# A change to a kernel

A Trainium2 kernel in raw Bass. Each change is traced through the code before it is run; then its result is given, and at the end why.

## The inputs

From the reference program:

~~~python
D_MODEL = 1024
BATCH = 1
SEQ = 512
DEPTH = 1
MIX_WIDTH = D_MODEL
N_BRANCH = 3
CONV_A_K = 3
CONF_K = 31
CHUNK = 128
SGU_HEADS = 8
SGU_HEAD_DIM = MIX_WIDTH // SGU_HEADS
D_FF = 4 * D_MODEL
EPS = 1e-6
IN_COLS = 3 * MIX_WIDTH + 2 * MIX_WIDTH + 2 * MIX_WIDTH + N_BRANCH * D_MODEL
SPLITS = tuple(int(s) for s in np.cumsum([MIX_WIDTH] * 7 + [D_MODEL] * 2))
kernel_name = "hybrid_conv_sgu_gated_block"
_drawn_inputs = setup_inputs
def setup_inputs(seed: int = 0) -> dict:
    key = jax.random.key(seed)
    ks = jax.random.split(key, 24)
    n = jax.random.normal
    f32 = jnp.float32
    def gain(k, shape):
        return 1.0 + 0.05 * n(k, shape, f32)
    return {
        "x": n(ks[0], (BATCH, SEQ, D_MODEL), f32),
        "norm_mix_pre": gain(ks[1], (DEPTH, D_MODEL)),
        "norm_mix_post": gain(ks[2], (DEPTH, D_MODEL)),
        "norm_ffn_pre": gain(ks[3], (DEPTH, D_MODEL)),
        "norm_ffn_post": gain(ks[4], (DEPTH, D_MODEL)),
        "w_in": n(ks[5], (DEPTH, D_MODEL, IN_COLS), f32) * D_MODEL ** -0.5,
        "conv_a_w": n(ks[6], (DEPTH, CONV_A_K, MIX_WIDTH), f32) * CONV_A_K ** -0.5,
        "conf_dw_w": n(ks[7], (DEPTH, CONF_K, MIX_WIDTH), f32) * CONF_K ** -0.5,
        "conf_dw_b": 0.02 * n(ks[8], (DEPTH, MIX_WIDTH), f32),
        "conf_ln_g": gain(ks[9], (DEPTH, MIX_WIDTH)),
        "conf_ln_b": 0.02 * n(ks[10], (DEPTH, MIX_WIDTH), f32),
        "sgu_ln_g": gain(ks[11], (DEPTH, MIX_WIDTH)),
        "sgu_ln_b": 0.02 * n(ks[12], (DEPTH, MIX_WIDTH), f32),
        "sgu_ws": n(ks[13], (DEPTH, SGU_HEADS, CHUNK, CHUNK), f32) * CHUNK ** -0.5,
        "sgu_b": 1.0 + 0.1 * n(ks[14], (DEPTH, SGU_HEADS, CHUNK), f32),
        "w_branch": n(ks[15], (DEPTH, N_BRANCH, MIX_WIDTH, D_MODEL), f32) * MIX_WIDTH ** -0.5,
        "w_out": n(ks[16], (DEPTH, D_MODEL, D_MODEL), f32) * D_MODEL ** -0.5,
        "w_ff1": n(ks[17], (DEPTH, D_MODEL, D_FF), f32) * D_MODEL ** -0.5,
        "w_ff2": n(ks[18], (DEPTH, D_FF, D_MODEL), f32) * D_FF ** -0.5,
    }
def setup_inputs(seed=0):
    import zlib
    import numpy as np
    out = dict(_drawn_inputs(seed))
    spreads = {}
    factors = {'conf_dw_b': 4.471,
     'conf_ln_g': 2.931,
     'conf_ln_b': 8.0,
     'sgu_ln_g': 4.687,
     'sgu_ln_b': 8.0}
    for name, (base, spread) in spreads.items():
        noise = np.random.default_rng([zlib.crc32(name.encode()), seed]).standard_normal(out[name].shape)
        drawn = base * np.exp(spread * noise) if base else spread * noise
        out[name] = __import__('jax').numpy.asarray(drawn.astype(out[name].dtype))
    for name, factor in factors.items():
        out[name] = (out[name] * factor).astype(out[name].dtype)
    return out
~~~

## The kernel

This version passes the check below. Parts that the changes do not touch are left out, as marked.

~~~python
from contextlib import ExitStack
import concourse.bass as bass
from concourse import mybir
F32 = mybir.dt.float32
F32R = mybir.dt.float32r
ALU = mybir.AluOpType
ACT = mybir.ActivationFunctionType
P = 128
D = 1024
SEQ = 512
KT = D // P
CH = SEQ // P
# ... lines 13 to 16 left out
QUARTERS = 4
# ... lines 18 to 20 left out
RING = 4
RAW = 2
WARM = 9
FIRST = 1 + 2 * P
X_LOADS = ((0,), (1,), (2, 3), (4, 5), (6, 7))
SUMSQ_BEFORE = {0: (0, 1), 1: (2, 3)}
NORMED_BEHIND = {3: (0, 1, 2, 3), 4: (4, 5, 6, 7)}
COL_A = 0
COL_CONF = COL_A + CONV_A
COL_CONF_B = COL_CONF + CONF_K
COL_LN_G = COL_CONF_B + 1
# ... lines 32 to 34 left out
COLS = COL_SGU_B + 1
ROW_MIX_POST, ROW_FFN_PRE, ROW_FFN_POST = range(3)
U_V = 0
# ... lines 38 to 48 stand in the diff
BLOCK_UNITS = KT
SET_OF = {1: "11", 2: "12", 4: "22", 5: "22-21", 3: "21+12-11-22", 6: "21-22-11", 7: "11-21"}
X_DONE = {"11": 4, "12": 4, "22": 7, "22-21": 8, "21+12-11-22": 9, "21-22-11": 10, "11-21": 11}
H_ORDER = ("22", "22-21", "11", "12", "21+12-11-22", "21-22-11", "11-21")
H_SLOT = {"22": 4, "22-21": 0, "11-21": 0, "11": 1, "21-22-11": 1, "12": 2, "21+12-11-22": 3}
PLAIN = {1: (0, 0), 2: (1, 0), 3: (1, 1)}
ADDED = {6: (1, 1), 4: (1, 0)}
MADE = (5, 7)
MADE_OF = {5: ((0, 0), (0, 1)), 7: ((1, 1), (0, 1))}
MADE_UNITS = 2 * len(MADE)
SUM_BYTES = 8192
MATRICES = 2 * QUARTERS
# ... lines 61 to 74 left out
    _, f, product, h = piece_of(u)
# ... lines 76 to 78 left out
def ff_loads(u):
    many = sum(is_loaded(v) for v in earlier_in_slot(u)) + 1
    return 16 * (U_FF // RAW + many if ff_slot(u) < RAW else many)
def sums_in_slot(u):
    return 16 * (sum(by_dma(v) for v in earlier_in_slot(u)) + 1)
def block_at(f, block):
    k_half, n_half = block
# ... lines 86 to 92 stand in the diff
    return 6 if product == 2 else up_bank(q, product)
ON_TOP_OF = {6: 1, 7: 6, 4: 7, 3: 5}
ADDS = {1: (1, 0, 1), 2: (1, 0, 1), 5: (0, 1, -1), 3: (1, 1, -1), 6: (1, 1, -1), 7: (0, 1, -1), 4: (0, 0, 1)}
# ... lines 96 to 117 left out
class Count:
    def __init__(self, first, i=None, per=0):
        self.first, self.i, self.per = first, i, per
    def plus(self, n):
        return Count(self.first + n, self.i, self.per)
    def times(self, n, more=0):
        here = n * self.first + more
        return here if self.i is None else self.i * (n * self.per) + here
    @property
    def ring(self):
        return self.first % RING
    @property
    def raw(self):
        return self.first % RAW
    def loads(self):
        here = 16 * (self.first // RAW + 1)
# ... lines 134 to 140 stand in the diff
        def sb(name, shape, dt=F32):
            place[name] = -(-nc.sbuf_base // 32) * 32
            return ctx.enter_context(nc.sbuf_tensor(name, shape, dt))
        def over(name, shape, first, skip=0, dt=F32):
            return nc.alloc_sbuf_tensor_at(name, shape, dt, offset=place[first] + 4 * skip)
        def sem(name):
            return ctx.enter_context(nc.semaphore(name))
        raw = sb("raw", [P, RAW, D])
        w_hi = sb("w_hi", [P, RING, D], F32R)
        w_lo = sb("w_lo", [P, RING, D], F32R)
        b_hi = sb("b_hi", [P, KT, SEQ], F32R)
        b_lo = sb("b_lo", [P, KT, SEQ], F32R)
        a_hi = sb("a_hi", [P, KT, SEQ], F32R)
        a_lo = sb("a_lo", [P, KT, SEQ], F32R)
        c_hi = sb("c_hi", [P, KT, SEQ], F32R)
        c_lo = sb("c_lo", [P, KT, SEQ], F32R)
        wide = sb("wide", [P, CH * D])
        by_token = wide[:, :].rearrange("p (c n) -> p c n", c=CH)
        merged = wide[:, :].rearrange("p (k t) -> p k t", k=KT)
        glu = sb("glu", [P, KT, PAD + SEQ])
        glu_flat = glu[:, :, :].rearrange("p k t -> p (k t)")
        row = [glu_flat[:, n * D:(n + 1) * D] for n in range(3)]
        weighted = glu_flat[:, 3 * D:4 * D]
        nrm = glu_flat[:, 0:KT * SEQ].rearrange("p (k t) -> p k t", k=KT)
        xt_all = glu_flat[:, 0:KT * (SEQ + 1)].rearrange("p (k t) -> p k t", k=KT)
        xt = xt_all[:, :, 1:]
        conf_flat = sb("conf", [P, KT * SEQ])
        conf = conf_flat[:, :].rearrange("p (k t) -> p k t", k=KT)
# ... lines 169 to 176 left out
        y_a = sb("y_a", [P, SEQ])
# ... lines 178 to 193 left out
        ps = ctx.enter_context(nc.psum_tensor("ps", [P, 8, 512], F32))
# ... lines 195 to 202 left out
        def set_over(name, first, skip=0, many=4):
            return over(name, [P, many, CH, HALF_T], first, skip * D, dt=F32R)
# ... lines 205 to 209 left out
        for n, name in enumerate(("11", "12", "22", "11-21")):
            xs_hi[name], xs_lo[name] = x_plain_hi[:, n], x_plain_lo[:, n]
        for n, name in enumerate(("22-21", "21-22-11", "21+12-11-22")):
            xs_hi[name], xs_lo[name] = x_diff_hi[:, n], x_diff_lo[:, n]
        hs_hi, hs_lo = {}, {}
        for name, n in H_SLOT.items():
# ... lines 216 to 221 stand in the diff
        h_of = {"22": plain("h22", "duo"), "21": plain("h21", "y_a"), "11": plain("h11", "conf", 0),
                "12": plain("h12", "conf", 1)}
        back = over("back", [P, CH, D], "b_hi")
        end = over("end", [P, 4, D], "b_lo")
        end_row = end[:, 0, :]
# ... lines 227 to 232 stand in the diff
        x_again = sem("x_again")
        table_ready = sem("table_ready")
        first_loaded = sem("first_loaded")
# ... lines 236 to 245 left out
        rows_again = sem("rows_again")
# ... lines 247 to 249 left out
        w_lo_ready = sem("w_lo_ready")
        unit_done = sem("unit_done")
# ... lines 252 to 289 left out
        gated = sem("gated")
        merged_ready = sem("merged_ready")
        merged_hi = sem("merged_hi")
        merged_lo = sem("merged_lo")
# ... lines 294 to 307 left out
        y_c_lo = sem("y_c_lo")
# ... lines 309 to 336 left out
        block = ctx.enter_context(nc.Block())
        @block.sync
        def _(sp):
            def load(unit, slot):
                sp.dma_start(raw[:, slot, :], units_d[unit]).then_inc(raw_loaded[slot], 16)
            def x_load(c):
                sp.dma_start(resid[:, c, :], x_d[c * P:(c + 1) * P, :]).then_inc(x_loaded[c], 16)
            def xt_load(n):
                ks = X_LOADS[n]
# ... lines 346 to 352 left out
            for u in range(RAW, 3 * RAW):
                sp.wait_ge(w_lo_ready, u - RAW + 1)
                load(u, u % RAW)
                if u == RAW:
                    xt_load(4)
                elif u < 2 * RAW + 1:
                    for c in range(CH // 2):
                        x_load(CH // 2 * (u - RAW - 1) + c)
# ... lines 361 to 370 stand in the diff
                    slot = ff_slot(u)
                    if earlier_in_slot(u):
                        sp.wait_ge(w_lo_ready, earlier_in_slot(u)[-1] + 1)
                    elif slot < 2:
                        sp.wait_ge(w_lo_ready, u - RAW + 1)
                    elif slot < 4:
                        sp.wait_ge(spatial_done, KT)
                        sp.wait_ge(a_step, 3 * KT)
# ... lines 379 to 385 stand in the diff
                        sp.wait_ge(mixed_kept[CH - 2 + h], 16)
                        sp.wait_ge(sumsq_ready, 4 * CH)
                    if product in MADE:
                        src = made_d[(2 * q + f) * MADE_UNITS + 2 * MADE.index(product) + h]
                    else:
                        src = units_d[block_of(u, PLAIN[product])]
                    sp.dma_start(slots[slot], src).then_inc(raw_loaded[slot], 16)
            ff_load(0, UP, 1)
            ff_load(0, UP, 2)
            for product in MADE:
                sp.wait_ge(made[product], 16 * MATRICES)
# ... lines 397 to 436 left out
        def _(pool):
# ... lines 438 to 446 left out
            def inverse_rms(n, column, second=None):
                nonlocal steps
                pool.wait_ge(sumsq_ready, max(column, second or 0) + 1)
                other = 0.0 if second is None else sumsq[:, second:second + 1]
# ... lines 451 to 458 left out
            def load_spatial(j, slot):
                pool.dma_start(ws_raw[:, slot, :], ws_d[j]).then_inc(spatial_loaded[slot], 16)
                pool.dma_start(bs_row[:, slot, :],
                               bs_d[j:j + 1, :].to_broadcast([P, P])).then_inc(spatial_loaded[slot], 16)
            def load_sums(j, slot):
                pool.dma_start(sum_row[:, slot, :],
                               col_sums_d[j:j + 1, :].to_broadcast([P, P])).then_inc(spatial_loaded[slot], 16)
            def second_block(m, product):
# ... lines 467 to 476 stand in the diff
                                        compare_op=ALU.is_ge, fill=0.0, base=0, pattern=[[1, P]],
                                        channel_multiplier=-1).then_inc(ws_masked, 1)
# ... lines 479 to 487 left out
            nc.gpsimd.tensor_scalar(v_rstd[:, 0, :], mv[:, :, 1], 1.0, EPS, ALU.mult,
                                    ALU.add).then_inc(v_rstd_ready, 1)
# ... lines 490 to 492 left out
            for j in range(KT):
                if j >= 2:
                    pool.wait_ge(s_step, 3 * (j - 1))
                    load_spatial(j, j % 2)
                    load_sums(j, j % 2)
# ... lines 498 to 507 stand in the diff
                    nc.gpsimd.tensor_copy(u_act[:, :], conf[:, j, :]).then_inc(chan_sum, 1)
                else:
                    pool.wait_ge(chan_sum, j)
                    nc.gpsimd.tensor_tensor(u_act[:, :], u_act[:, :], conf[:, j, :],
                                            ALU.add).then_inc(chan_sum, 1)
            for j in range(1, KT):
# ... lines 514 to 516 left out
                nc.gpsimd.tensor_tensor(nrm[:, 0, :], nrm[:, 0, :], nrm[:, j, :],
                                        ALU.add).then_inc(sq_sum, 1)
# ... lines 519 to 521 left out
            def add_block(q, f, product, halves=(0, 1)):
                for h in halves:
                    u = ff_unit(q, f, product, h)
                    slot = ff_slot(u)
# ... lines 526 to 542 left out
        def _(act):
            def copy_hi(dst, src, scale=1.0):
                return nc.scalar.activation(dst, src, ACT.Copy, scale=scale)
            def split_hi(u, into=None, free=True):
                act.wait_ge(raw_loaded[u.raw], u.loads())
                if free and u.first >= RING:
                    act.wait_ge(unit_done, u.times(1, 1 - RING))
                copy_hi(w_hi[:, u.ring, :] if into is None else into,
                        raw[:, u.raw, :]).then_inc(w_hi_ready, 1)
# ... lines 552 to 561 left out
            def after(u):
                act.wait_ge(unit_done, u.times(1, 1))
# ... lines 564 to 571 left out
            def gain_hi(n):
                act.wait_ge(xt_loaded[n], 16)
                for k in X_LOADS[n]:
                    nc.scalar.activation(c_hi[:, k, :], xt[:, k, :], ACT.Copy,
                                         scale=xt_all[:, k, 0:1]).then_inc(gained_hi, 1)
            act.wait_ge(first_loaded, 16)
            nc.scalar.activation(c_hi[:, 0, 0:2 * P], xt[:, 0, 0:2 * P], ACT.Copy,
                                 scale=xt_all[:, 0, 0:1]).then_inc(first_hi, 1)
            act.wait_ge(xt_loaded[0], 16)
            nc.scalar.activation(c_hi[:, 0, 2 * P:], xt[:, 0, 2 * P:], ACT.Copy,
                                 scale=xt_all[:, 0, 0:1]).then_inc(gained_hi, 1)
            act.wait_ge(raw_loaded[0], 16)
            copy_hi(w_hi[:, 0, HALF:], raw[:, 0, HALF:]).then_inc(w_hi_ready, 1)
            gain_hi(1)
            for n in range(1, CH):
                gain_hi(n + 1)
                split_hi(Count(n))
            def xn_hi(ks):
# ... lines 590 to 595 stand in the diff
                for c in SUMSQ_BEFORE.get(n, ()):
                    act.wait_ge(x_loaded[c], 16)
                    if c == 0:
# ... lines 599 to 603 left out
                if n == CH - 2:
                    act.wait_ge(rstd_spread, 1)
                    nc.scalar.activation(row_rstd[:, :], ps[:, 2 * CH - 1, :], ACT.Copy).then_inc(row_rstd_ready, 1)
                split_hi(u.plus(RING))
                if n == 2 * CH - 2:
                    act.wait_ge(ws_turned, 1)
                    nc.scalar.activation(sum_by_head, ps[0:KT, CH - 1, 0:P], ACT.Copy).then_inc(sums_copied, 1)
# ... lines 611 to 613 left out
                if n % CH == CH - 1:
                    half = n // CH
                    for c in range(CH):
                        act.wait_ge(rstd_ready, c + 1)
                        nc.scalar.activation(by_token[:, c, half * HALF:(half + 1) * HALF],
# ... lines 619 to 625 stand in the diff
                              ).then_inc(first_copied[f], 16)
            def mix_tile(u, j, b):
                tile = j.times(1)
# ... lines 629 to 631 left out
                after(u)
                if j.first:
                    act.wait_ge(glu_ready, j.times(1))
                nc.scalar.activation(th, ps[:, 0, :], ACT.Tanh, scale=0.5).then_inc(th_ready, 1)
# ... lines 636 to 640 left out
                nc.scalar.activation(conf[:, tile, :], glu[:, tile, 0:SEQ], ACT.Identity,
                                     bias=cols[:, tile, COL_CONF_B:COL_CONF_B + 1],
                                     scale=cols[:, tile, COL_CONF:COL_CONF + 1]
# ... lines 644 to 680 left out
            def gate(u, n, b):
                after(u)
                if n.first >= 2:
                    act.wait_ge(gated, n.times(1, -1))
                nc.scalar.activation(duo[:, b, :], ps[:, 2 * b, :], ACT.Tanh,
                                     scale=0.5).then_inc(gate_ready, 1)
                split_hi(u.plus(RING))
            def behind_branch(u):
                after(u.plus(1))
                split_hi(u.plus(1 + RING))
            for b in range(2):
                gate(Count(U_GATE + 2 * b), Count(b), b)
                behind_branch(Count(U_GATE + 2 * b))
            with act.Fori(0, KT // 2 - 1) as i:
                for b in range(2):
# ... lines 696 to 701 stand in the diff
                if j in (2, 3):
                    for t in range(4 * (j - 2), 4 * (j - 1)):
                        act.wait_ge(centred, t + 1)
                        nc.scalar.activation(nrm[:, t, :], conf[:, t, :], ACT.Square).then_inc(squared, 1)
# ... lines 706 to 708 left out
                if j == 4:
                    act.wait_ge(sq_sum, KT - 1)
                    act.wait_ge(stat_done, 1)
                    copy_hi(stat_hi[:, :], nrm[:, 0, :]).then_inc(stat_hi_ready, 1)
                behind_branch(u)
                if j == 0:
                    act.wait_ge(chan_sum, KT)
                    copy_hi(stat_hi[:, :], u_act[:, :]).then_inc(stat_hi_ready, 1)
                for t in SILU_TILES.get(j, ()):
                    act.wait_ge(scaled, t + 1)
                    nc.scalar.activation(nrm[:, t, :], conf[:, t, :], ACT.Identity,
                                         bias=cols[:, t, COL_LN_B:COL_LN_B + 1],
                                         scale=cols[:, t, COL_LN_G:COL_LN_G + 1]).then_inc(affine, 1)
                    act.wait_ge(affine, t + 1)
                    nc.scalar.activation(conf[:, t, :], nrm[:, t, :], ACT.Tanh,
                                         scale=0.5).then_inc(silu_th, 1)
# ... lines 725 to 743 stand in the diff
                for n in units:
                    act.wait_ge(unit_done, U_OUT + n + 1)
                    ff_hi(U_FF + n, free=False)
            def part(c):
                return slice(c % 2 * P, (c % 2 + 1) * P)
            def x_turned(c):
                for g in range(2):
                    act.wait_ge(turned, 2 * c + g + 1)
                    src = ps[:, 2 * c + g, :].rearrange("p (k t) -> p k t", k=CH)
                    if c < 2:
                        name = ("11", "12")[g]
                        dst = x_of[name][:, :, part(c)]
# ... lines 756 to 903 left out
        def _(dve):
            def lo(dst, src, hi, scale=None):
                if scale is None:
                    return nc.vector.tensor_tensor(dst, src, hi, ALU.subtract)
                return nc.vector.scalar_tensor_tensor(out=dst, in0=src, scalar=scale, in1=hi,
                                                      op0=ALU.mult, op1=ALU.subtract)
            def split_lo(u, into=None, hi=None):
                dve.wait_ge(w_hi_ready, u.times(1, 1))
                lo(w_lo[:, u.ring, :] if into is None else into, raw[:, u.raw, :],
                   w_hi[:, u.ring, :] if hi is None else hi).then_inc(w_lo_ready, 1)
# ... lines 914 to 917 left out
            def after(u):
                dve.wait_ge(unit_done, u.times(1, 1))
# ... lines 920 to 941 left out
            for n in range(2 * CH):
# ... lines 943 to 955 left out
                for k in ks:
                    dve.wait_ge(act_hi_ready, k + 1)
                    lo(a_lo[:, k, :], xt[:, k, :], a_hi[:, k, :]).then_inc(act_lo_ready, 1)
# ... lines 959 to 962 left out
            nc.vector.tensor_scalar(taps, taps, 0.5, None, ALU.mult).then_inc(cols_scaled, 1)
            statistics(1)
            dve.wait_ge(bn_ready, 2 * CH)
            for c in range(CH):
                nc.vector.bn_aggr(mv[:, c, :], bn[:, c, :, :]).then_inc(bn_ready, 1)
            dve.wait_ge(v_rstd_ready, 2)
# ... lines 969 to 974 stand in the diff
            def conf_taps(tile, first, many, before):
                for n in range(many):
# ... lines 977 to 979 left out
                    nc.vector.scalar_tensor_tensor(
                        out=conf[:, tile, :], in0=glu[:, tile, k:k + SEQ],
                        scalar=cols[:, tile, COL_CONF + k:COL_CONF + k + 1], in1=conf[:, tile, :],
                        op0=ALU.mult, op1=ALU.add).then_inc(conf_tap, 1)
# ... lines 984 to 1064 left out
            def add_branch(u, n, j, b, first=False):
                after(u.plus(1))
                dve.wait_ge(gate_ready, n.times(1, 1))
                into = merged[:, j.times(1), :] if first else y_a[:, :]
                if not first and n.first > KT:
                    dve.wait_ge(merged_ready, n.times(1, -KT))
                nc.vector.scalar_tensor_tensor(out=into, in0=duo[:, b, :], scalar=1.0,
                                               in1=ps[:, 2 * b + 1, :], op0=ALU.add,
                                               op1=ALU.mult).then_inc(gated, 1)
                if not first:
                    dve.wait_ge(gated, n.times(1, 1))
                    nc.vector.tensor_tensor(merged[:, j.times(1), :], merged[:, j.times(1), :],
                                            y_a[:, :], ALU.add).then_inc(merged_ready, 1)
# ... lines 1078 to 1091 left out
            for j in range(KT):
# ... lines 1093 to 1114 left out
                if j == 0:
                    dve.wait_ge(stat_hi_ready, 1)
                    lo(stat_lo[:, :], u_act[:, :], stat_hi[:, :]).then_inc(stat_lo_ready, 1)
                for t in SILU_TILES.get(j, ()):
                    dve.wait_ge(silu_th, t + 1)
                    nc.vector.scalar_tensor_tensor(out=nrm[:, t, :], in0=conf[:, t, :], scalar=1.0,
                                                   in1=nrm[:, t, :], op0=ALU.add,
                                                   op1=ALU.mult).then_inc(silu, 1)
# ... lines 1123 to 1139 stand in the diff
                return slice(c % 2 * P, (c % 2 + 1) * P)
            def x_lo(name, done, at=slice(0, HALF_T)):
                dve.wait_ge(x_hi_ready, done)
                lo(xs_lo[name][:, :, at], x_of[name][:, :, at], xs_hi[name][:, :, at]).then_inc(x_lo_ready, 1)
            def x_turned(c):
# ... lines 1145 to 1148 left out
                src = ps[:, 2 * c + 1, :].rearrange("p (k t) -> p k t", k=CH)
# ... lines 1150 to 1369 left out
        def _(pe):
# ... lines 1371 to 1377 left out
            def ready(u):
                pe.wait_ge(w_lo_ready, u.times(1, 1))
            def channel_unit(u, hi, low, bank, before_tile=None):
                ready(u)
                for k in range(KT):
                    if before_tile:
                        before_tile(k)
                    w = slice(k * P, (k + 1) * P)
                    mm = products(bank, w_hi[:, u.ring, w], w_lo[:, u.ring, w], hi[:, k, :], low[:, k, :],
                                  k == 0, k == KT - 1)
                mm.then_inc(unit_done, 1)
# ... lines 1389 to 1491 left out
            def pair(u, hi, low, b, whole=None):
                channel_unit(u, a_hi, a_lo, 2 * b)
                if whole is not None:
                    pe.wait_ge(whole, KT)
                channel_unit(u.plus(1), hi, low, 2 * b + 1)
# ... lines 1497 to 1504 left out
            for j in range(KT):
                u = Count(U_GATE + 2 * KT + 2 * j)
                channel_unit(u, a_hi, a_lo, 2 * (j % 2))
                if j == 2:
                    statistic(0)
                pe.wait_ge(y_s_lo, KT)
# ... lines 1511 to 1523 stand in the diff
                        turn(c, c, 2 * c)
            resident_products(U_OUT, c_hi, c_lo, a_hi, a_lo,
                              lambda piece: pe.wait_ge(merged_lo, 2 * piece + 2), turn_between)
            def on(product):
                return product in ON_TOP_OF
            def up_unit(q, product, h, between=None):
# ... lines 1530 to 1532 left out
                for e in range(2):
                    out = ps[:, up_bank(q, product) + h, e * HALF_T:(e + 1) * HALF_T]
                    free = on(product) or e == 1
                    for k in range(CH):
# ... lines 1537 to 1539 left out
                        nc.tensor.matmul(out, w_hi[:, u % RING, w], low[:, k, :], start=False, stop=False,
                                         skip_group_check=free)
# ... lines 1542 to 1594 left out
def kernel(x, norm_mix_pre, norm_mix_post, norm_ffn_pre, norm_ffn_post, w_in, conv_a_w, conf_dw_w,
# ... lines 1596 to 1600 left out
    def channel_units(w):
        return w.reshape(KT, P, -1, P).transpose(2, 1, 0, 3).reshape(-1, P, D)
    def token_units(w):
        return w.reshape(CH, 2, P, 2, HALF).transpose(3, 0, 2, 1, 4).reshape(-1, P, D)
# ... lines 1605 to 1617 stand in the diff
        "x_in": np.asarray(x)[0],
        "xt_in": np.concatenate([np.asarray(norm_mix_pre)[0][:, None], np.asarray(x)[0].T],
                                axis=1).reshape(KT, P, SEQ + 1),
        "units_in": np.concatenate(units),
        "cols_in": by_channel.reshape(COLS, KT, P).transpose(2, 1, 0),
# ... lines 1623 to 1635 left out
~~~

## The check

Each version is built for the chip and then run in the instruction-level simulator with its race detector on. The run must end, and the outputs must be finite and agree with the reference within bounds. A version can fail by a data race, a semaphore race, a deadlock, NaN or inf, wrong values, a read of memory that it has not written, or a refusal by the build. The simulator fills memory that was never written with NaN and refuses most reads of bytes that still belong to an earlier tile.

## Change 1, to the kernel above

~~~diff
--- before.py
+++ after.py
@@ -38,11 +38,18 @@
 U_MIX = U_V + 2 * CH
 PER_TILE = 6
 U_GATE = U_MIX + PER_TILE * KT
-U_OUT = U_GATE + 3 * 2 * KT
+U_G = U_GATE + 4 * KT
+G_UNITS = 14
+U_B = U_G + G_UNITS
+U_OUT = U_B + KT
 U_FF = U_OUT + KT
 HALF_T = SEQ // 2
 UP, DOWN = 0, 1
 ORDER = ((1, 2, 5, 3, 6, 7, 4), (5, 1, 2, 3, 6, 7, 4))
+assert G_UNITS == 2 * len(ORDER[UP])
+D_G = U_G
+D_B = D_G + KT
+D_FF = D_B + 2 * KT
 PER_BLOCK = 2 * len(ORDER[UP])
 PER_QUARTER = 2 * PER_BLOCK
 UNITS = U_FF + QUARTERS * PER_QUARTER
@@ -86,7 +93,19 @@
     return 2 * (2 * k_half + n_half) if f == UP else CH * n_half + 2 * (1 - k_half)
 def block_of(u, block):
     q, f, _, h = piece_of(u)
-    return U_FF + (2 * q + f) * BLOCK_UNITS + block_at(f, block) + h
+    return D_FF + (2 * q + f) * BLOCK_UNITS + block_at(f, block) + h
+G_MADE = (5, 7, 6, 4)
+G_SUMS = MATRICES * MADE_UNITS
+G_FIRST = {5: (0, 0), 7: (1, 1), 6: (1, 1), 4: (1, 0)}
+G_SECOND = {5: (0, 1), 7: (0, 1)}
+G_SOURCE = {6: 5, 4: 6}
+G_SETS = {"22-21": 0, "11-21": 1, "21-22-11": 2, "21+12-11-22": 3}
+def g_unit(product, h):
+    return U_G + 2 * ORDER[UP].index(product) + h
+def g_made(product):
+    return G_SUMS + 2 * G_MADE.index(product)
+def g_block(block):
+    return D_G + block_at(UP, block)
 def up_bank(q, product):
     return 4 if product == 2 else 2 * (q % 2) if product in (1, 6, 7, 4) else 2 - 2 * (q % 2)
 def down_bank(q, product):
@@ -134,7 +153,8 @@
         return here if self.i is None else self.i * (16 * self.per // RAW) + here
 def build(nc, x_d, xt_d, units_d, cols_d, rows_d, ws_d, bs_d, wsr_d, out_d):
     kept_d = nc.dram_tensor("mixed_kept", (SEQ, D), F32, kind="Internal").ap()
-    made_d = nc.dram_tensor("weight_sums", (MATRICES * MADE_UNITS, P, D), F32, kind="Internal").ap()
+    made_d = nc.dram_tensor("weight_sums", (G_SUMS + 2 * len(G_MADE), P, D), F32, kind="Internal").ap()
+    xn_d = nc.dram_tensor("normed_x", (2, P, KT, HALF_T), F32, kind="Internal").ap()
     col_sums_d = nc.dram_tensor("spatial_sums", (KT, P), F32, kind="Internal").ap()
     with ExitStack() as ctx:
         place = {}
@@ -216,6 +236,19 @@
             hs_hi[name], hs_lo[name] = (h_hi[:, n], h_lo[:, n]) if n < 4 else (h22_hi[:, 0], h22_lo[:, 0])
         def plain(name, first, skip=0):
             return over(name, [P, CH, HALF_T], first, skip * D)
+        g_home = nrm
+        g_of = {name: g_home[:, CH * n:CH * (n + 1), HALF_T * t:HALF_T * (t + 1)]
+                for name, (t, n) in {"22": (0, 0), "21": (0, 1), "11": (1, 1), "12": (1, 0)}.items()}
+        xn_pair = [over(f"xn_pair{n}", [P, 2, CH, HALF_T], "conf", 2 * D * n) for n in range(2)]
+        xn_raw = {"21": xn_pair[0][:, 0], "22": xn_pair[0][:, 1], "11": xn_pair[1][:, 0], "12": xn_pair[1][:, 1]}
+        xn_diff = {"22-21": xn_raw["22"], "11-21": xn_raw["21"], "21-22-11": xn_raw["11"],
+                   "21+12-11-22": xn_raw["12"]}
+        g_hi, g_lo = set_over("g_hi", "c_hi"), set_over("g_lo", "c_lo")
+        gs_hi = {name: g_hi[:, n] for name, n in G_SETS.items()}
+        gs_lo = {name: g_lo[:, n] for name, n in G_SETS.items()}
+        for name, (t, k) in {"11": (0, 0), "12": (0, 1), "22": (1, 1)}.items():
+            gs_hi[name] = a_hi[:, CH * k:CH * (k + 1), HALF_T * t:HALF_T * (t + 1)]
+            gs_lo[name] = a_lo[:, CH * k:CH * (k + 1), HALF_T * t:HALF_T * (t + 1)]
         x_of = {"11": plain("x11", "b_hi", 3), "12": plain("x12", "b_lo", 3), "21": plain("x21", "y_a"),
                 "22-21": plain("x22_21", "conf"), "21-22-11": plain("x_s2", "c_hi", 0),
                 "21+12-11-22": plain("x_s4", "c_hi", 1), "11-21": plain("x_s3", "c_hi", 2)}
@@ -227,6 +260,15 @@
         last_weighted = {2: end[:, 1, :], 3: end[:, 2, :], 0: end[:, 3, :], 1: over("end_a", [P, D], "a_hi")}
         raw_loaded = [sem(f"raw_loaded{n}") for n in range(SLOTS)]
         first_copied = [sem(f"first_copied{f}") for f in range(2)]
+        g_summed = {product: sem(f"g_summed{product}") for product in G_MADE}
+        xn_stored = sem("xn_stored")
+        xn_loaded = [sem(f"xn_loaded{n}") for n in range(2)]
+        g_diff = sem("g_diff")
+        g_hi_ready = sem("g_hi_ready")
+        g_lo_ready = sem("g_lo_ready")
+        g_kept = sem("g_kept")
+        g_joined = sem("g_joined")
+        g_tanh = sem("g_tanh")
         made = {product: sem(f"made{product}") for product in MADE}
         raw_added = [sem(f"raw_added{n}") for n in range(SLOTS)]
         x_loaded = [sem(f"x_loaded{n}") for n in range(CH)]
@@ -361,10 +403,24 @@
             sp.dma_start(cols[:, :, :], cols_d).then_inc(cols_loaded, 16)
             sp.wait_ge(sumsq_ready, 1)
             sp.dma_start(ws_all, wsr_d).then_inc(ws_all_loaded, 16)
-            with sp.Fori(3, U_FF // RAW) as i:
+            with sp.Fori(3, U_G // RAW) as i:
                 for slot in range(RAW):
                     sp.wait_ge(w_lo_ready, i * RAW + (slot - RAW + 1))
                     load(i * RAW + slot, slot)
+            for product in ORDER[UP]:
+                for h in range(2):
+                    u = g_unit(product, h)
+                    sp.wait_ge(w_lo_ready, u - RAW + 1)
+                    if product in G_MADE:
+                        sp.wait_ge(g_summed[product], 32)
+                        sp.dma_start(raw[:, u % RAW, :], made_d[g_made(product) + h]
+                                     ).then_inc(raw_loaded[u % RAW], 16)
+                    else:
+                        load(g_block(PLAIN[product]) + h, u % RAW)
+            with sp.Fori(U_B // RAW, U_FF // RAW) as i:
+                for slot in range(RAW):
+                    sp.wait_ge(w_lo_ready, i * RAW + (slot - RAW + 1))
+                    load(i * RAW + (slot + D_B - U_B), slot)
             def ff_load(q, f, product, halves=(0, 1)):
                 for h in halves:
                     u = ff_unit(q, f, product, h)
@@ -379,7 +435,7 @@
                         sp.wait_ge(s_step, 3 * KT)
                         sp.wait_ge(stat_done, 2)
                     elif slot < 6:
-                        sp.wait_ge(y_c_lo, KT)
+                        sp.wait_ge(merged_ready, 2 * KT)
                     elif slot < 8:
                         sp.wait_ge(mixed_in, 4 * CH)
                     else:
@@ -467,10 +523,27 @@
                 q, f = divmod(m, 2)
                 pool.wait_ge(first_copied[f], 16 * len(MADE) * (q + 1 if product == 5 else QUARTERS))
                 at = m * MADE_UNITS + 2 * MADE.index(product)
-                source = U_FF + m * BLOCK_UNITS + block_at(f, MADE_OF[product][1])
+                source = D_FF + m * BLOCK_UNITS + block_at(f, MADE_OF[product][1])
                 pool.dma_start(made_d[at:at + 2].rearrange("h p n -> (h p) n"),
                                units_d[source:source + 2].rearrange("h p n -> (h p) n"),
                                accum_op=ALU.add, max_dma_last_dim=SUM_BYTES).then_inc(made[product], 16)
+            def g_sum(product, step):
+                into = made_d[g_made(product):g_made(product) + 2].rearrange("h p n -> (h p) n")
+                if step == 0:
+                    at = g_block(G_FIRST[product])
+                    pool.dma_start(into, units_d[at:at + 2].rearrange("h p n -> (h p) n")
+                                   ).then_inc(g_summed[product], 16)
+                    return
+                pool.wait_ge(g_summed[product], 16)
+                if product in G_SOURCE:
+                    pool.wait_ge(g_summed[G_SOURCE[product]], 32)
+                    at = g_made(G_SOURCE[product])
+                    other = made_d[at:at + 2]
+                else:
+                    at = g_block(G_SECOND[product])
+                    other = units_d[at:at + 2]
+                pool.dma_start(into, other.rearrange("h p n -> (h p) n"), accum_op=ALU.add,
+                               max_dma_last_dim=SUM_BYTES).then_inc(g_summed[product], 16)
             def mask_spatial(slot, loads):
                 pool.wait_ge(spatial_loaded[slot], loads)
                 nc.gpsimd.affine_select(out=ws_raw[:, slot, :], in_=ws_raw[:, slot, :],
@@ -498,10 +571,13 @@
                 mask_spatial(j % 2, 48 * (j // 2 + 1))
                 if j:
                     second_block(j - 1, 5)
+                    g_sum(G_MADE[(j - 1) // 2], (j - 1) % 2)
             second_block(MATRICES - 1, 5)
             for j in range(KT):
                 if j % 2 == 0:
                     second_block(j // 2, 7)
+                elif j == 1:
+                    g_sum(G_MADE[3], 1)
                 pool.wait_ge(conf_tap, KT * (N_OWN + N_NEXT) + N_LATE * (j + 1))
                 if j == 0:
                     pool.wait_ge(s_step, 3 * KT)
@@ -590,6 +666,9 @@
                 for k in ks:
                     act.wait_ge(xn_ready, k + 1)
                     copy_hi(a_hi[:, k, :], xt[:, k, :]).then_inc(act_hi_ready, 1)
+                if ks and ks[-1] == KT - 1:
+                    for t in range(2):
+                        act.dma_start(xn_d[t], xt[:, :, HALF_T * t:HALF_T * (t + 1)]).then_inc(xn_stored, 16)
             for n in range(2 * CH):
                 u = Count(U_V + n)
                 after(u)
@@ -619,7 +698,7 @@
                                              ps[:, half * CH + c, :], ACT.Gelu_apprx_tanh,
                                              scale=rstd[:, c:c + 1]).then_inc(v_ready, 1)
             def copy_first(j, f, product):
-                source = j.times(BLOCK_UNITS, U_FF + block_at(f, MADE_OF[product][0]))
+                source = j.times(BLOCK_UNITS, D_FF + block_at(f, MADE_OF[product][0]))
                 into = j.times(MADE_UNITS, 2 * MADE.index(product))
                 act.dma_start(made_d[bass.ds(into, 2)].rearrange("h p n -> (h p) n"),
                               units_d[bass.ds(source, 2)].rearrange("h p n -> (h p) n")
@@ -696,6 +775,10 @@
                     u = Count(U_GATE + 4 + 2 * b, i, 4)
                     gate(u, Count(2 + b, i, 2), b)
                     behind_branch(u)
+            def load_xn(n):
+                t = 1 - n
+                act.dma_start(xn_pair[n][:, :, :, :].rearrange("p h k t -> p (h k t)"),
+                              xn_d[t].rearrange("p k t -> p (k t)")).then_inc(xn_loaded[n], 16)
             for j in range(KT):
                 u = Count(U_GATE + 2 * KT + 2 * j)
                 gate(u, Count(KT + j), j % 2)
@@ -725,19 +808,78 @@
                 for t in SILU_TILES.get(j, ()):
                     act.wait_ge(silu, t + 1)
                     copy_hi(b_hi[:, t, :], nrm[:, t, :], 0.5).then_inc(y_c_hi, 1)
+                if j == KT - 2:
+                    load_xn(0)
+            load_xn(1)
+            def g_done(product, h):
+                act.wait_ge(unit_done, g_unit(product, h) + 1)
+            def g_behind(product, h):
+                split_hi(Count(g_unit(product, h) + RING))
+            def g_set_hi(name, done):
+                act.wait_ge(g_diff, done)
+                copy_hi(gs_hi[name], xn_diff[name][:, :, :]).then_inc(g_hi_ready, 1)
+            def g_keep(product, name, h=None):
+                bank = up_bank(0, product)
+                if h is None:
+                    dst, src = g_of[name], ps[:, bank:bank + 2, :].rearrange("p b (e t) -> p (b e) t", e=2)
+                else:
+                    dst = g_of[name][:, 2 * h:2 * h + 2, :]
+                    src = ps[:, bank + h, :].rearrange("p (e t) -> p e t", e=2)
+                nc.scalar.activation(dst, src, ACT.Copy).then_inc(g_kept, 1)
+            def g_gate(name, sign):
+                nc.scalar.activation(g_of[name], g_of[name], ACT.Tanh, scale=0.5 * sign).then_inc(g_tanh, 1)
+            g_set_hi("22-21", 1)
+            g_done(1, 0)
+            g_behind(1, 0)
+            g_done(1, 1)
+            g_behind(1, 1)
             act.wait_ge(y_c_lo, KT)
+            g_keep(1, "22")
+            g_done(2, 0)
+            g_behind(2, 0)
+            g_set_hi("21+12-11-22", 4)
+            g_set_hi("21-22-11", 3)
+            g_done(2, 1)
+            g_behind(2, 1)
+            g_set_hi("11-21", 2)
+            for h in range(2):
+                g_done(5, h)
+                g_keep(5, "11", h)
+                g_behind(5, h)
+            g_done(3, 0)
+            g_behind(3, 0)
+            act.wait_ge(g_joined, 1)
+            g_gate("22", 1.0)
+            g_done(3, 1)
+            g_keep(3, "21")
+            g_behind(3, 1)
+            for h in range(2):
+                g_done(6, h)
+                g_behind(6, h)
+            act.wait_ge(g_lo_ready, len(G_SETS))
             act.dma_start(resid[:, :, :], x_d.rearrange("(c p) n -> p c n", p=P)).then_inc(x_again, 16)
-            for n, r in enumerate((ROW_MIX_POST, ROW_FFN_PRE)):
-                act.dma_start(row[n], rows_d[r:r + 1, :].to_broadcast([P, D])).then_inc(rows_again, 16)
-            with act.Fori(0, KT // 2) as i:
-                for b in range(2):
-                    u = Count(U_GATE + 4 * KT + 2 * b, i, 4)
-                    j = Count(b, i, 2)
-                    gate(u, Count(2 * KT + b, i, 2), b)
-                    after(u.plus(1))
-                    act.wait_ge(merged_ready, j.times(1, KT + 1))
-                    copy_hi(c_hi[:, j.times(1), :], merged[:, j.times(1), :], 0.5).then_inc(merged_hi, 1)
-                    split_hi(u.plus(1 + RING))
+            act.wait_ge(g_joined, 3)
+            g_gate("21", -1.0)
+            for h in range(2):
+                g_done(7, h)
+                g_behind(7, h)
+            act.wait_ge(g_joined, 5)
+            g_gate("11", -1.0)
+            for h in range(2):
+                g_done(4, h)
+                g_behind(4, h)
+            bank = up_bank(0, 4)
+            nc.scalar.activation(g_of["12"], ps[:, bank:bank + 2, :].rearrange("p b (e t) -> p (b e) t", e=2),
+                                 ACT.Tanh, scale=0.5).then_inc(g_tanh, 1)
+            for j in range(KT):
+                u = Count(U_B + j)
+                after(u)
+                split_hi(u.plus(RING))
+                act.wait_ge(merged_ready, KT + j + 1)
+                copy_hi(c_hi[:, j, :], merged[:, j, :], 0.5).then_inc(merged_hi, 1)
+                if j == CH - 1:
+                    for n, r in enumerate((ROW_MIX_POST, ROW_FFN_PRE)):
+                        act.dma_start(row[n], rows_d[r:r + 1, :].to_broadcast([P, D])).then_inc(rows_again, 16)
             for n in range(CH):
                 split_hi(Count(U_OUT + CH + n), resident(a_hi, n), free=False)
             def first_ff(units):
@@ -969,6 +1111,7 @@
             for c in range(CH):
                 nc.vector.tensor_scalar(by_token[:, c, :], by_token[:, c, :], mv[:, c, 0:1],
                                         v_rstd[:, 1, c:c + 1], ALU.subtract, ALU.mult).then_inc(v_normed, 1)
+            dve.wait_ge(xn_stored, 32)
             nc.vector.memset(glu[:, :, 0:PAD], 0.0).then_inc(pads_ready, 1)
             nc.vector.memset(prod[:, 0:CONV_A - 1], 0.0).then_inc(pads_ready, 1)
             dve.wait_ge(pads_ready, 2)
@@ -1123,17 +1266,84 @@
                 for t in SILU_TILES.get(j, ()):
                     dve.wait_ge(y_c_hi, t + 1)
                     lo(b_lo[:, t, :], nrm[:, t, :], b_hi[:, t, :], 0.5).then_inc(y_c_lo, 1)
-            with dve.Fori(0, KT // 2) as i:
-                for b in range(2):
-                    u = Count(U_GATE + 4 * KT + 2 * b, i, 4)
-                    j = Count(b, i, 2)
-                    after(u)
-                    split_lo(u.plus(RING))
-                    add_branch(u, Count(2 * KT + b, i, 2), j, b)
-                    split_lo(u.plus(1 + RING))
-                    dve.wait_ge(merged_hi, j.times(1, 1))
-                    lo(c_lo[:, j.times(1), :], merged[:, j.times(1), :], c_hi[:, j.times(1), :],
-                       0.5).then_inc(merged_lo, 1)
+            def g_done(product, h):
+                dve.wait_ge(unit_done, g_unit(product, h) + 1)
+            def g_behind(product, h):
+                split_lo(Count(g_unit(product, h) + RING))
+            def g_minus(name, first, second):
+                nc.vector.scalar_tensor_tensor(out=xn_diff[name][:, :, :], in0=xn_diff[first][:, :, :], scalar=-1.0,
+                                               in1=xn_raw[second][:, :, :], op0=ALU.mult,
+                                               op1=ALU.subtract).then_inc(g_diff, 1)
+            def g_less(name, first, second):
+                nc.vector.tensor_tensor(xn_diff[name][:, :, :], xn_raw[first][:, :, :], xn_raw[second][:, :, :],
+                                        ALU.subtract).then_inc(g_diff, 1)
+            def g_set_lo(name, done):
+                dve.wait_ge(g_hi_ready, done)
+                lo(gs_lo[name], xn_diff[name][:, :, :], gs_hi[name]).then_inc(g_lo_ready, 1)
+            def g_join(product, name, h=None):
+                bank = up_bank(0, product)
+                if h is None:
+                    at, src = g_of[name], ps[:, bank:bank + 2, :].rearrange("p b (e t) -> p (b e) t", e=2)
+                else:
+                    at = g_of[name][:, 2 * h:2 * h + 2, :]
+                    src = ps[:, bank + h, :].rearrange("p (e t) -> p e t", e=2)
+                nc.vector.tensor_tensor(at, src, at, ALU.add).then_inc(g_joined, 1)
+            dve.wait_ge(xn_loaded[0], 16)
+            g_less("22-21", "22", "21")
+            g_done(1, 0)
+            g_behind(1, 0)
+            g_set_lo("22-21", 1)
+            g_done(1, 1)
+            g_behind(1, 1)
+            dve.wait_ge(xn_loaded[1], 16)
+            g_less("11-21", "11", "21")
+            dve.wait_ge(g_diff, 2)
+            g_minus("21-22-11", "22-21", "11")
+            dve.wait_ge(g_diff, 3)
+            g_minus("21+12-11-22", "21-22-11", "12")
+            g_done(2, 0)
+            g_behind(2, 0)
+            g_set_lo("21+12-11-22", 2)
+            g_done(2, 1)
+            g_behind(2, 1)
+            dve.wait_ge(g_kept, 1)
+            g_join(2, "22")
+            g_set_lo("21-22-11", 3)
+            g_done(5, 0)
+            g_behind(5, 0)
+            g_set_lo("11-21", 4)
+            g_done(5, 1)
+            g_behind(5, 1)
+            for h in range(2):
+                g_done(3, h)
+                g_behind(3, h)
+            dve.wait_ge(g_kept, 4)
+            for h in range(2):
+                g_done(6, h)
+                g_join(6, "21", h)
+                g_behind(6, h)
+            for h in range(2):
+                g_done(7, h)
+                g_join(7, "11", h)
+                g_behind(7, h)
+            for h in range(2):
+                g_done(4, h)
+                g_behind(4, h)
+            for j in range(KT):
+                u = Count(U_B + j)
+                after(u)
+                if j == 0:
+                    dve.wait_ge(g_tanh, 4)
+                dve.wait_ge(merged_ready, KT + j)
+                nc.vector.scalar_tensor_tensor(out=y_a[:, :], in0=g_home[:, j, :], scalar=1.0,
+                                               in1=ps[:, 4 + j % 4, :], op0=ALU.add,
+                                               op1=ALU.mult).then_inc(gated, 1)
+                dve.wait_ge(gated, 2 * KT + j + 1)
+                nc.vector.tensor_tensor(merged[:, j, :], merged[:, j, :], y_a[:, :],
+                                        ALU.add).then_inc(merged_ready, 1)
+                split_lo(u.plus(RING))
+                dve.wait_ge(merged_hi, j + 1)
+                lo(c_lo[:, j, :], merged[:, j, :], c_hi[:, j, :], 0.5).then_inc(merged_lo, 1)
             for n in range(CH):
                 split_lo(Count(U_OUT + CH + n), resident(a_lo, n), resident(a_hi, n))
             def part(c):
@@ -1511,13 +1721,37 @@
                 channel_unit(u.plus(1), c_hi, c_lo, 2 * (j % 2) + 1)
                 if j == 4:
                     statistic(1)
-            first_gate = Count(U_GATE + 4 * KT)
-            channel_unit(first_gate, a_hi, a_lo, 0)
-            channel_unit(first_gate.plus(1), b_hi, b_lo, 1, lambda k: pe.wait_ge(y_c_lo, k + 1))
-            pair(first_gate.plus(2), b_hi, b_lo, 1)
-            with pe.Fori(0, KT // 2 - 1) as i:
-                for b in range(2):
-                    pair(Count(U_GATE + 4 * KT + 4 + 2 * b, i, 4), b_hi, b_lo, b)
+            def g_bank_free(product, h):
+                if product == 3:
+                    pe.wait_ge(g_kept, 2 + h)
+                elif product == 6:
+                    pe.wait_ge(g_kept, 1)
+                elif product in (7, 4):
+                    pe.wait_ge(g_joined, {7: 2, 4: 4}[product] + h)
+            for product in ORDER[UP]:
+                name = SET_OF[product]
+                again = product in ON_TOP_OF
+                if name in G_SETS:
+                    pe.wait_ge(g_lo_ready, 1 + ("22-21", "21+12-11-22", "21-22-11", "11-21").index(name))
+                for h in range(2):
+                    u = g_unit(product, h)
+                    ready(Count(u))
+                    g_bank_free(product, h)
+                    for e in range(2):
+                        out = ps[:, up_bank(0, product) + h, e * HALF_T:(e + 1) * HALF_T]
+                        free = again or e == 1
+                        for k in range(CH):
+                            w = slice((CH * e + k) * P, (CH * e + k + 1) * P)
+                            nc.tensor.matmul(out, w_hi[:, u % RING, w], gs_hi[name][:, k, :],
+                                             start=not free and k == 0, stop=False, skip_group_check=free)
+                            nc.tensor.matmul(out, w_hi[:, u % RING, w], gs_lo[name][:, k, :], start=False, stop=False,
+                                             skip_group_check=free)
+                            mm = nc.tensor.matmul(out, w_lo[:, u % RING, w], gs_hi[name][:, k, :], start=False,
+                                                  stop=k == CH - 1, skip_group_check=free)
+                    mm.then_inc(unit_done, 1)
+            pe.wait_ge(y_c_lo, KT)
+            for j in range(KT):
+                channel_unit(Count(U_B + j), b_hi, b_lo, 4 + j % 4)
             def turn_between(n, piece):
                 for c in range(CH - 1):
                     if (n, piece) == (BLOCKS.index((c, 1)) + 2, 1):
@@ -1605,13 +1839,14 @@
     a_h, a_b, a_c, c_a, c_g, s_u, s_v, g_a, g_c, g_s = np.split(np.asarray(w_in)[0], 10, axis=1)
     w_branch, w_out = np.asarray(w_branch)[0], np.asarray(w_out)[0]
     w_ff1, w_ff2 = np.asarray(w_ff1)[0], np.asarray(w_ff2)[0]
+    def block_units(w):
+        return w.reshape(2, CH, P, 2, 2, 2, P).transpose(0, 3, 4, 2, 5, 1, 6).reshape(-1, P, D)
     def interleave(*parts):
         return np.stack([channel_units(p) for p in parts], axis=1).reshape(-1, P, D)
     units = [token_units(s_v), interleave(c_g, c_a, a_h, a_c, a_b, s_u), interleave(g_a, w_branch[0]),
-             interleave(g_s, w_branch[2]), interleave(g_c, w_branch[1]), token_units(w_out)]
+             interleave(g_s, w_branch[2]), block_units(g_c), channel_units(w_branch[1]), token_units(w_out)]
     for q in range(QUARTERS):
-        up = w_ff1[:, q * D:(q + 1) * D].reshape(2, CH, P, 2, 2, 2, P)
-        units += [up.transpose(0, 3, 4, 2, 5, 1, 6).reshape(-1, P, D), token_units(w_ff2[q * D:(q + 1) * D])]
+        units += [block_units(w_ff1[:, q * D:(q + 1) * D]), token_units(w_ff2[q * D:(q + 1) * D])]
     by_channel = np.concatenate([np.asarray(a)[0].reshape(-1, D) for a in
                                  (conv_a_w, conf_dw_w, conf_dw_b, conf_ln_g, conf_ln_b, sgu_ln_g, sgu_ln_b)])
     arrays = {
~~~

### Trace

1. Hunks in order.
- Constants: `U_G`, `U_B`, `D_G`, `D_B`, `D_FF` separate the schedule index from the DRAM index.
- Block helpers: `block_of`, `G_MADE`, `G_SETS`, `g_unit`, `g_made`, `g_block`.
- DRAM: `made_d` grows to 40 units and `xn_d` is new.
- Views: `g_home` on `nrm`, `xn_pair` on conf, `g_hi`/`g_lo` on `c_hi`/`c_lo`, plain sets on `a_hi`/`a_lo`. Thirteen semaphores are added.
- SP: G loads through `raw`, and the wait for slots 4 and 5.
- Pool: `g_sum`, and the source index of `second_block`.
- ACT: store and reload of normed x, seven-product gate, gating, B loop, later `x_again` and row loads.
- DVE: differences, low parts, joins, B loop, and a wait before the glu pads.
- PE: seven products in banks 0 to 5, then B units in banks 4 to 7.
- Host: `block_units` for g_c, and `w_branch[1]` as channel units.

2. Indices. `token_units` yields 8 units, so U_MIX=8, U_GATE=56, U_G=88, U_B=102, U_OUT=110, U_FF=118. On the DRAM side D_G=88, D_B=96, D_FF=112. The host list is 8+48+16+16+8+8+8=112, which matches D_FF. Loop `Fori(3, 44)` ends at unit 87; fourteen G loads cover 88..101; `Fori(51, 59)` covers 102..117 and reads DRAM 96..111. All boundaries are even, so `raw` parity and `16 * (first // RAW + 1)` stay right.

3. Does the ring survive U_FF % 4 moving from 0 to 2? U_OUT is 110 and U_FF is 118, both residue 2, so `ff_hi(U_FF + n)` after `U_OUT + n + 1` reuses the freed ring slot. `up_unit` uses `u % RING`. The body of `resident_products` is left out; it takes the base as an argument, but its ring indexing cannot be read.

4. Weight sums. Pool calls run 5 step 0 (j=1), 5 step 1, 7 step 0, 7 step 1, 6 step 0, 6 step 1, 4 step 0 (j=7), then 4 step 1 at j=1 of the second loop. Each accumulate waits for 16 on its own semaphore, and the source (5 for 6, 6 for 4) for 32. That meets the Trainium skill's DMA page, which says a dependent DMA must wait on the earlier one's full completion. Results: W5=W11+W12, W7=W22+W12, W6=W22+W5, W4=W21+W6. Rows `g_made` 32..39 fit in 40. SP waits for 32 before loading.

5. Are the signs right? `g_minus` computes -first-second. "21-22-11" becomes -(22-21)-11, as named. "21+12-11-22" becomes -(21-22-11)-12 = 11+22-21-12, the negative of its name. Is that a wrong value?

6. Write P1=X11·W11, P2=X12·W21, P5=(X22-X21)·W5, P6=(X21-X22-X11)·W6, P7=(X11-X21)·W7, P4=X22·W4, P3=set·W22. In P1+P6+P5 the W11 terms cancel: X11+(21-22-11)+(22-21)=0. W12 has -X11. W22 has 21-22-11. Adding P3 with 11+22-21-12 leaves W22 with -X12. The sum is -(X11W12+X12W22), minus the upper right block. So the computed sign is needed, and `g_gate("21", -1.0)` undoes it.
P1+P6+P7+P5 gives W12: -11+11-21=-X21 and W22: -X22, minus the lower right; `g_gate("11", -1.0)` fits. P1+P6+P7+P4 gives W11: 11+21-22-11+22=X21, W21: X22, W12: 21-22-11+11-21+22=0, W22: 0, the lower left, sign plus. The name is only loose.

7. Layout. `block_units` gives columns (e, k, n), and PE takes `(CH * e + k) * P`. Banks `(b e) t` become channel tiles 2h+e, matching `g_of`. `xn_d[1-n]` gives pair 0 the second token half, with k halves "21" and "22". The plain sets slice `a_hi` the same way.

8. Storage of normed x. ACT issues `act.dma_start(xn_d[t], xt...)` after the wait for xn_ready 8. DVE waits `xn_stored, 32` before its pad memsets, the first printed overwrite of that memory; later ACT waits on DVE (`glu_ready` and so on) order the reload after the store.

9. Reload into conf. `load_xn(0)` covers conf tiles 0..3 and is issued after j=6; `load_xn(1)` covers tiles 4..7 after j=7. ACT waits `silu, t + 1` for each tile it has handled, which ends the DVE read of conf[t]. `SILU_TILES` is left out; it must hold tiles 0..3 by j=6. The second load follows all of them.

10. In-place differences. "22-21" overwrites raw 22; "11-21" overwrites raw 21 after DVE has waited for `g_hi_ready` 1, hence after the first difference. Third and fourth wait for `g_diff` 2 and 3 and overwrite raw 11 and raw 12, whose last uses are there. Low parts wait for `g_hi_ready` 1..4 in the order of ACT's copies, and PE's index tuple has the same order.

11. Is `c_hi` free when `g_set_hi("22-21", 1)` writes it? The j=7 `behind_branch` waits on the last unit that reads `c_hi`. DVE writes `c_lo` after `g_done(1, 0)`. Merged parts return there only after `after(Count(U_B + j))`, past every G product.

12. Banks. Product 1 has no bank wait. Bank 0 was read by ACT's gate of j=6, whose following `split_hi` feeds `split_lo(U_G)` before `ready(U_G)`. Bank 1 was read by DVE's `add_branch`; `ready(U_G + 1)` needs the split after that call. Product 5 in banks 2 and 3 needs `g_behind(1, h)`, after the j=7 reads. Product 3 waits for `g_kept` 2 and 3; 6 for 1; 7 for `g_joined` 2 and 3; 4 for 4 and 5. Each count names the read of that bank. These satisfy the Trainium skill's PSUM page on keeping two engines out of one bank. B unit 4 returns to bank 4 after `split_lo(U_B + 4)`, which follows the j=0 read. What last read the banks of `statistic` is left out; it must precede the silu tiles.

13. Accumulation. For products 1, 2 and 5 only e=0, k=0 starts and clears the bank; e=1 finds clear bits and overwrites. Products 6, 7, 4 and 3 add onto set bits.

14. Does any wait cycle? ACT needs `g_diff` 4 before splitting U_G+7; DVE makes it after `g_behind(1, 1)`, which ACT already served. ACT then makes `g_hi_ready` 2 and 3, split U_G+7, then 4; DVE consumes them in that order. ACT's wait for `g_joined` 3 sits after `g_behind(6, 1)`, past all that DVE needs for it. Fourteen behinds on each side reach U_B+3, and the B loop reaches U_OUT+3. No cycle.

15. Tail. `g_home` is first written after `y_c_lo, KT`, when `nrm` has been read. Joins wait `g_kept` 1 and 4; the B loop waits `g_tanh` 4. Row loads overlay tiles 0..3 and wait merged_ready 12, after their reads. `merged_ready` still ends at 16 and `gated` at 24. `x_again` waits `g_lo_ready` 4, so even an alias with conf would be safe.

16. No fault appears in the printed lines. The riskiest access is the reload of normed x over conf, closed by `act.wait_ge(silu, t + 1)` if the unseen tile table covers 0..3 by j=6; the unseen ring indexing of `resident_products` is the other doubt. A pass is forecast.

Verdict before the run: it passes the check (chance of passing: 77 in 100).

### Result

The version passed the check.

## Why change 1 passed

A near version read memory that it had not written, or went out of bounds:

~~~text
RuntimeError: Attempt to read data for sbuf tensor xn_22_63 (id: 54) accessed memory that's potentially conflicting with
  - conf (line 163, 
~~~

From that version to this one:

~~~diff
--- before.py
+++ after.py
@@ -240,5 +240,6 @@
         g_of = {name: g_home[:, CH * n:CH * (n + 1), HALF_T * t:HALF_T * (t + 1)]
                 for name, (t, n) in {"22": (0, 0), "21": (0, 1), "11": (1, 1), "12": (1, 0)}.items()}
-        xn_raw = {name: plain(f"xn_{name}", "conf", n) for n, name in enumerate(("21", "22", "11", "12"))}
+        xn_pair = [over(f"xn_pair{n}", [P, 2, CH, HALF_T], "conf", 2 * D * n) for n in range(2)]
+        xn_raw = {"21": xn_pair[0][:, 0], "22": xn_pair[0][:, 1], "11": xn_pair[1][:, 0], "12": xn_pair[1][:, 1]}
         xn_diff = {"22-21": xn_raw["22"], "11-21": xn_raw["21"], "21-22-11": xn_raw["11"],
                    "21+12-11-22": xn_raw["12"]}
@@ -777,6 +778,6 @@
             def load_xn(n):
                 t = 1 - n
-                act.dma_start(conf_flat[:, 2 * D * n:2 * D * (n + 1)], xn_d[t].rearrange("p k t -> p (k t)")
-                              ).then_inc(xn_loaded[n], 16)
+                act.dma_start(xn_pair[n][:, :, :, :].rearrange("p h k t -> p (h k t)"),
+                              xn_d[t].rearrange("p k t -> p (k t)")).then_inc(xn_loaded[n], 16)
             for j in range(KT):
                 u = Count(U_GATE + 2 * KT + 2 * j)
~~~

The easiest place to break was the reload of normed x into the bytes of `conf`. Order alone is not enough there. The check "refuses most reads of bytes that still belong to an earlier tile", so here the DMA must write under the tensor name that the first reader uses.

The passing version does this. `xn_pair` is placed over `conf`, `load_xn` writes all of `xn_pair[n][:, :, :, :]`, and each `xn_raw` entry is a view of that same `xn_pair`. `g_less("22-21", "22", "21")` therefore reads bytes written under its own name, after `dve.wait_ge(xn_loaded[0], 16)`.

The near version made four separate tensors with `plain(f"xn_{name}", "conf", n)` but loaded through `conf_flat[:, 2 * D * n:2 * D * (n + 1)]`. The address and the semaphores were the same. The message says that the read of `xn_22_63` conflicts with `conf`: no write had been made as `xn_22`. The first reader printed is likely that `g_less`; the message names the tensors, not the instruction. The rule comes from the check and the message, not from a skill page.

The other risks close in the printed code, apart from the left-out lines named below: the storage order through `silu`, the bank waits on `g_kept` and `g_joined`, and the negated sums undone by `g_gate("21", -1.0)` and `g_gate("11", -1.0)`.

The trace in hindsight. The forecast was right, but partly on other grounds: steps 9 and 10 closed the reload by order ("ACT waits `silu, t + 1`") and did not ask under which name the DMA writes the bytes that DVE reads, which is where the near version failed.

One sentence of step 14 is false in its order, without effect on its conclusion: ACT makes `g_hi_ready` 2 and 3 before it splits U_G+7, but DVE takes 2, then `g_behind(2, 1)` for U_G+7, then 3, then `g_behind(5, 0)`, then 4, so it does not consume them "in that order". No cycle follows, because ACT needs nothing from those DVE steps to make them. The algebra of step 6, the bank counts of step 12 and the split counts of step 14 hold on recount.

Left-out lines carried part of step 3 (the body of `resident_products`), step 9 (`SILU_TILES`) and step 12 (the earlier use of banks 4 to 7 and, without saying so, the place of the DVE split after `add_branch` in the j loop). The pass settles these doubts for the simulator's run; on the chip they are not run.

To carry over. When a change reuses a buffer's bytes through a new overlay, check that the load writes through the same tensor that the first read names; a correct address and a correct semaphore did not satisfy this check.
